# A change to a kernel

A Trainium2 kernel in raw Bass. Each change is traced through the code before it is run; then its result is given, and at the end why.

## The inputs

From the reference program:

~~~python
D_MODEL = 1024
BATCH = 1
SEQ = 512
DEPTH = 2
N_META = 16
MIX_WIDTH = D_MODEL
POOL_WIDTH = MIX_WIDTH // 2
POOL_GROUPS = 4
POOL_GROUP_DIM = POOL_WIDTH // POOL_GROUPS
POOL_WINDOWS = (2, 4, 8, 16)
GLA_WIDTH = MIX_WIDTH - POOL_WIDTH
GLA_HEADS = 4
GLA_KEY_WIDTH = GLA_WIDTH // 2
GLA_DK = GLA_KEY_WIDTH // GLA_HEADS
GLA_DV = GLA_WIDTH // GLA_HEADS
GLA_GATE_RANK = 16
GLA_GATE_TEMP = 16.0
GLA_CHUNK = 64
GLA_PAD = GLA_CHUNK - N_META
D_FF = 2816
IN_PROJ_COLS = POOL_WIDTH + 2 * GLA_KEY_WIDTH + 2 * GLA_WIDTH + GLA_GATE_RANK
DEEPNORM_ALPHA = (2.0 * DEPTH) ** 0.25
DEEPNORM_BETA = (8.0 * DEPTH) ** -0.25
LN_EPS = 1e-5
RMS_EPS = 1e-6
kernel_name = "hymba_pool_gla_macaron_deepnorm"
_drawn_inputs = setup_inputs
def setup_inputs(seed: int = 0) -> dict:
    key = jax.random.key(seed)
    ks = jax.random.split(key, 24)
    f32 = jnp.float32
    def nrm(k, shape, scale):
        return jax.random.normal(k, shape, f32) * scale
    L = DEPTH
    return {
        "x": nrm(ks[0], (BATCH, SEQ, D_MODEL), 1.0),
        "meta_tokens": nrm(ks[1], (N_META, D_MODEL), 1.0),
        "ffn1_w_gate": nrm(ks[2], (L, D_MODEL, D_FF), D_MODEL ** -0.5),
        "ffn1_w_up": nrm(ks[3], (L, D_MODEL, D_FF), D_MODEL ** -0.5),
        "ffn1_w_down": nrm(ks[4], (L, D_FF, D_MODEL), DEEPNORM_BETA * D_FF ** -0.5),
        "ln1_g": 1.0 + nrm(ks[5], (L, D_MODEL), 0.02),
        "ln1_b": nrm(ks[6], (L, D_MODEL), 0.02),
        "w_in": nrm(ks[7], (L, D_MODEL, IN_PROJ_COLS), D_MODEL ** -0.5),
        "w_gate_up": nrm(ks[8], (L, GLA_GATE_RANK, GLA_KEY_WIDTH), GLA_GATE_RANK ** -0.5),
        "b_gate": nrm(ks[9], (L, GLA_KEY_WIDTH), 0.1),
        "w_pool": nrm(ks[10], (L, POOL_GROUPS, POOL_GROUP_DIM, POOL_GROUP_DIM), POOL_GROUP_DIM ** -0.5),
        "pool_scale": 1.0 + nrm(ks[11], (L, POOL_WIDTH), 0.1),
        "gla_norm_g": 1.0 + nrm(ks[12], (L, GLA_WIDTH), 0.02),
        "w_out": nrm(ks[13], (L, MIX_WIDTH, D_MODEL), DEEPNORM_BETA * MIX_WIDTH ** -0.5),
        "ln2_g": 1.0 + nrm(ks[14], (L, D_MODEL), 0.02),
        "ln2_b": nrm(ks[15], (L, D_MODEL), 0.02),
        "ffn2_w_gate": nrm(ks[16], (L, D_MODEL, D_FF), D_MODEL ** -0.5),
        "ffn2_w_up": nrm(ks[17], (L, D_MODEL, D_FF), D_MODEL ** -0.5),
        "ffn2_w_down": nrm(ks[18], (L, D_FF, D_MODEL), DEEPNORM_BETA * D_FF ** -0.5),
        "ln3_g": 1.0 + nrm(ks[19], (L, D_MODEL), 0.02),
        "ln3_b": nrm(ks[20], (L, D_MODEL), 0.02),
    }
def setup_inputs(seed=0):
    import zlib
    import numpy as np
    out = dict(_drawn_inputs(seed))
    spreads = {}
    factors = {'b_gate': 6.077, 'gla_norm_g': 8.0}
    for name, (base, spread) in spreads.items():
        noise = np.random.default_rng([zlib.crc32(name.encode()), seed]).standard_normal(out[name].shape)
        drawn = base * np.exp(spread * noise) if base else spread * noise
        out[name] = __import__('jax').numpy.asarray(drawn.astype(out[name].dtype))
    for name, factor in factors.items():
        out[name] = (out[name] * factor).astype(out[name].dtype)
    return out
~~~

## The kernel

This version passes the check below. Parts that the changes do not touch are left out, as marked.

~~~python
from contextlib import ExitStack
import concourse.bass as bass
from concourse import mybir
F32 = mybir.dt.float32
F32R = mybir.dt.float32r
I32 = mybir.dt.int32
ALU = mybir.AluOpType
ACT = mybir.ActivationFunctionType
P = 128
D = 1024
SEQ = 512
DEPTH = 2
META = 16
T = SEQ + META
HALF = T // 2
KC = D // P
FF = 2816
MT = FF // P
PHASES = ((0, 8), (8, 8), (16, 6))
POOL_W = 512
GROUPS = 4
KEY_W = 256
HEADS = 4
DK = 64
DV = 128
RANK = 16
GATE_TEMP = 16.0
WINDOWS = (2, 4, 8, 16)
ALPHA = (2.0 * DEPTH) ** 0.25
DVE_CENTERS = 4
QUARTERS = 4
RMS_ROWS = HEADS * QUARTERS
LN_EPS = 1e-5
RMS_EPS = 1e-6
SLOTS = 4
RAWS = 2
TILES = 8
PIECE = TILES * P
CH = 128
NCH = SEQ // CH
TAIL = NCH * CH
LEVELS = (64, 32, 16, 8, 4, 2, 1)
FFN_PIECES = 2 * MT + len(PHASES) * KC
MIX_IN = 16
MIX_OUT = 8
LAYER_PIECES = 2 * FFN_PIECES + MIX_IN + MIX_OUT
IN_TILES = (4, 5, 6, 7, 8, 9, 10, 11, 0, 1, 2, 3, 12, 13, 14, 15)
C_LN = 0
C_BG = 48
C_PS = 50
C_GN = 54
C_WP = 64
C_GU = C_WP + GROUPS * P
C_GL = C_GU + KEY_W
C_ALL = C_GL + KC * RANK
CLASSIC = 4
BAND = 4
BLOCK = BAND * P
FAST = MT - CLASSIC
S_ORDER = (1, 3, 2, 4)
V_ORDER = (3, 1, 2, 4)
GROUPS_ORDER = ([("q", 0), ("q", 1), ("k", 0), ("k", 1)] + [("v", h) for h in range(4)]
# ... lines 63 to 65 left out
def gate_piece(l, f, m):
    phase = max(p for p, (m0, _) in enumerate(PHASES) if m0 <= m)
    return l * LAYER_PIECES + (f * (FFN_PIECES + MIX_IN + MIX_OUT) + 2 * m + KC * phase + 1)
def down_piece(l, f, p, mo):
    return l * LAYER_PIECES + (f * (FFN_PIECES + MIX_IN + MIX_OUT) + 2 * sum(PHASES[p]) + KC * p + mo + 1)
def first_piece(l, f):
    return l * LAYER_PIECES + f * (FFN_PIECES + MIX_IN + MIX_OUT)
def fast_index(l, f, m):
    return (2 * l + f) * FAST + m - CLASSIC
def whole(n):
    r = n % LAYER_PIECES
    if FFN_PIECES <= r < FFN_PIECES + MIX_IN + MIX_OUT:
        return True
    r -= 0 if r < FFN_PIECES else FFN_PIECES + MIX_IN + MIX_OUT
    for p, (m0, nm) in enumerate(PHASES):
        at = 2 * m0 + KC * p
        if at <= r < at + 2 * nm:
            return m0 + (r - at) // 2 < CLASSIC
    return True
def stream_ready(l, idx):
    kind, n = GROUPS_ORDER[idx]
    if kind == "w":
        return "pw_acc", l * 4 + (n + 1)
    if kind in "pg":
        done = 4 * (kind == "g") + n // 2
        if n % 2 == 0:
            return "out_acc", l * 8 + (done + 1)
        return "piece_done", l * LAYER_PIECES + (FFN_PIECES + MIX_IN + done + 1)
    base = {"q": 0, "k": 2, "v": 4, "u": 8, "r": 12}[kind]
    return "piece_done", l * LAYER_PIECES + (FFN_PIECES + base + n + 1)
START_ORDER = (("piece", 0), ("x", 0), ("piece", 1), ("piece", 2), ("x", 1), ("x", 2), ("piece", 3),
               ("x", 3), ("x", 4), ("x", 5), ("x", 6), ("x", 7))
START_LOW_ORDER = (("piece", 0), ("piece", 1), ("piece", 2), ("x", 0), ("x", 1), ("x", 2), ("piece", 3),
                   ("x", 3), ("x", 4), ("x", 5), ("x", 6), ("x", 7))
ALL = (0, HALF, 2)
OWN = (META, SEQ, 1)
def halved(span):
    return (span[0], (T - span[0]) // 2, 2)
def stat_blocks(span):
    return (T // 6, 6) if span == ALL else (SEQ // 4, 4)
def build(nc, x_t, stream, params, out_t):
    ctx = ExitStack()
    with ctx:
        def sb(name, shape, dt=F32, where=ctx):
            return where.enter_context(nc.sbuf_tensor(name, shape, dt))
        def sem(name):
            return ctx.enter_context(nc.semaphore(name))
# ... lines 113 to 115 left out
        X = sb("X", [P, KC, T])
# ... lines 117 to 183 left out
        PS = [ctx.enter_context(nc.psum_tensor(f"PS{i}", [P, 2, 512], F32)) for i in range(4)]
        def pair(i, span=ALL):
            return PS[i][:, 0:span[2], 0:span[1]]
        def rank_weights():
            return par[:, C_GL:C_ALL].rearrange("p (k r) -> p k r", r=RANK)
        def halves(ap, span=ALL):
            return ap[:, span[0]:T].rearrange("p (a b) -> p a b", a=span[2])
        def part(i, span, p):
            return PS[i][:, p, 0:halved(span)[1]]
        def tokens(span, p):
            n = halved(span)[1]
            return slice(span[0] + p * n, span[0] + (p + 1) * n)
        def matmul_parts(ps, span):
            first, n, count = span
            return [(PS[ps][:, i, 0:n], slice(first + i * n, first + (i + 1) * n)) for i in range(count)]
# ... lines 199 to 212 left out
        S = {n: sem(n) for n in names}
# ... lines 214 to 218 left out
        LN_PER = 3
        def wait_piece(eng, n):
            eng.wait_ge(lo_done[n % SLOTS], n // SLOTS + 1)
        def wait_raw(eng, n):
            eng.wait_ge(raw_full[n % RAWS], 16 * ((n - SLOTS) // RAWS + 1))
        def wait_stream(eng, l, idx):
            name, value = stream_ready(l, idx)
            eng.wait_ge(S[name], value)
# ... lines 227 to 243 left out
        def _(pool):
            def split(n):
                slot = n % SLOTS
                pool.wait_ge(S["raw_hi"], n + 1)
                nc.gpsimd.tensor_tensor(w_lo[:, slot, :], raw[:, slot % RAWS, :], w_hi[:, slot, :].bitcast(F32),
                                        ALU.subtract).then_inc(lo_done[slot], 1)
            nc.gpsimd.memset(level_mask[:, :, :], 1).then_inc(S["consts"], 1)
            nc.gpsimd.memset(ident_mask[:, :], 0).then_inc(S["consts"], 1)
# ... lines 252 to 270 left out
            for n in range(SLOTS, DEPTH * LAYER_PIECES):
                if whole(n):
                    split(n)
            pool.wait_ge(S["mean_first_copied"], DEPTH * LN_PER)
            pool.wait_ge(S["mean_copied"], DEPTH * LN_PER)
            for k in range(DVE_CENTERS, KC):
                nc.gpsimd.tensor_tensor(X[:, k, META:T], X[:, k, META:T], mean[:, META:T],
                                        ALU.subtract).then_inc(S["pool_centered"], 1)
        @block.tensor
        def _(pe):
            def tile_products(o, tok, slot, t, k, rhs_hi, rhs_lo, first, last):
                hi = w_hi[:, slot, t * P:(t + 1) * P]
                lo = w_lo[:, slot, t * P:(t + 1) * P]
                nc.tensor.matmul(o, hi, rhs_hi[:, k, tok], start=first, stop=False)
                nc.tensor.matmul(o, hi, rhs_lo[:, k, tok], start=False, stop=False)
                return nc.tensor.matmul(o, lo, rhs_hi[:, k, tok], start=False, stop=last)
# ... lines 287 to 289 left out
                def with_high(j, o, tok):
                    nc.tensor.matmul(o, hi[j], x_hi[:, k, tok], start=k == 0, stop=False)
                    nc.tensor.matmul(o, lo[j], x_hi[:, k, tok], start=False, stop=False)
# ... lines 293 to 314 left out
            def product(ps, slot, rhs_hi, rhs_lo, n, t0=0, span=ALL):
                for k in range(n):
                    for o, tok in matmul_parts(ps, span):
                        m = tile_products(o, tok, slot, t0 + k, k, rhs_hi, rhs_lo, k == 0, k == n - 1)
                return m
            def last_product(ps, slot, rhs_hi, rhs_lo, n, t0, span):
                for p, (o, tok) in enumerate(matmul_parts(ps, halved(span))):
                    for k in range(n):
                        m = tile_products(o, tok, slot, t0 + k, k, rhs_hi, rhs_lo, k == 0, k == n - 1)
                    m.then_inc(S["acc_first" if p == 0 else "piece_done"], 1)
            def fast_product(o, hi, lo, rhs_hi, rhs_lo, start, stop):
                for k in range(BAND):
                    w = slice(k * P, (k + 1) * P)
                    nc.tensor.matmul(o, hi[:, w], rhs_hi[:, k, :], start=start and k == 0, stop=False,
                                     skip_group_check=True)
                    nc.tensor.matmul(o, hi[:, w], rhs_lo[:, k, :], start=False, stop=False, skip_group_check=True)
                    m = nc.tensor.matmul(o, lo[:, w], rhs_hi[:, k, :], start=False, stop=stop and k == BAND - 1,
                                         skip_group_check=True)
                return m
# ... lines 334 to 345 left out
                def mixed(j):
                    return v_hi[:, j - 1, :, 0:n], v_lo[:, j - 1, :, 0:n]
                def summed(j):
                    pe.wait_ge(S["s_lo_done"], 4 * i + j)
                    return s_hi[:, j - 1, :], s_lo[:, j - 1, :]
# ... lines 351 to 364 left out
            def ffn(l, f, span):
                F22, FP, FD = l * 44 + 22 * f, first_piece(l, f), l * 32 + 16 * f
                LN = l * LN_PER + 2 * f
# ... lines 368 to 412 left out
            def ln_stats(LN, span):
                n_tok, blocks = stat_blocks(span)
                def columns(bank, sums, p):
                    for c in range(p * blocks // 2, (p + 1) * blocks // 2):
                        tok = slice(span[0] + c * n_tok, span[0] + (c + 1) * n_tok)
                        m = nc.tensor.matmul(PS[0][0:n_tok, bank, c:c + 1], sums[:, tok], ones_mean[:, 0:1],
                                             start=True, stop=True)
                    return m
                def spread_mean(p):
                    return nc.tensor.matmul(part(1, span, p), ones_mean[:, :], sum_x[:, tokens(span, p)],
                                            start=True, stop=True)
                def spread_rstd(p):
                    return nc.tensor.matmul(part(3, span, p), ones[0:n_tok, :], diag[0:n_tok, tokens(span, p)],
                                            start=True, stop=True)
# ... lines 427 to 432 left out
                columns(1, sum_sq, 0)
                spread_mean(0).then_inc(S["mean_first"], 1)
                pe.wait_ge(S["s1_done"], LN * 7 + 7)
                columns(0, sum_x, 1).then_inc(S["mean_acc"], 1)
                pe.wait_ge(S["s2_done"], LN * 7 + 7)
                columns(1, sum_sq, 1).then_inc(S["msq_acc"], 1)
                pe.wait_ge(S["resid_done"], LN * KC + KC)
                spread_mean(1).then_inc(S["mean_spread"], 1)
                pe.wait_ge(S["diag_first"], LN + 1)
                spread_rstd(0).then_inc(S["rstd_first"], 1)
                pe.wait_ge(S["diag_done"], LN + 1)
                spread_rstd(1).then_inc(S["rstd_spread"], 1)
            def group_free(l, idx):
                kind, n = GROUPS_ORDER[idx]
                at = {"q": ("qkv_evac", 8, n), "k": ("qkv_evac", 8, 2 + n), "v": ("qkv_evac", 8, 4 + n),
                      "u": ("u_evac", 4, n), "w": ("w_evac", 4, n), "r": ("sr_evac", 4, n),
                      "p": ("wop_evac", 8, n)}.get(kind)
                if kind == "g":
                    pe.wait_ge(S["resid_done"], l * 24 + (8 + n + 1))
                else:
                    pe.wait_ge(S[at[0]], l * at[1] + (at[2] + 1))
            def mixer(l, span):
                FP = l * LAYER_PIECES + FFN_PIECES
                LN = l * LN_PER + 1
# ... lines 457 to 467 left out
                def project(idx, span=ALL):
                    wait_piece(pe, FP + pieces[0])
                    group_free(l, idx - 2)
                    product(idx % 2, pieces[0] % 4, x_hi, x_lo, KC, span=span).then_inc(S["piece_done"], 1)
                    pieces[0] += 1
                def pool_product(idx, g):
                    pe.wait_ge(S["pool_done"], l * 4 + (g + 1))
                    group_free(l, idx - 2)
                    for half in range(2):
                        m = nc.tensor.matmul(PS[idx % 2][:, half, 0:HALF], par[:, C_WP + g * P:C_WP + (g + 1) * P],
                                             ft[:, g % 2, half * HALF:(half + 1) * HALF], start=True, stop=True)
                    m.then_inc(S["pw_acc"], 1)
                def gate_logits():
                    pe.wait_ge(S["glr_done"], l + 1)
                    for t in range(2):
                        for half in range(2):
                            m = nc.tensor.matmul(PS[2 + t][:, half, 0:HALF],
                                                 par[0:2 * RANK, C_GU + t * P:C_GU + (t + 1) * P],
                                                 glr[:, half * HALF:(half + 1) * HALF], start=True, stop=True)
                        m.then_inc(S["z_acc"], 1)
                def rows(h):
                    return slice((h % 2) * DK, (h % 2 + 1) * DK)
                def by_row_tiles():
                    return [(2 * hp + odd, c) for hp in range(2) for c in range(NCH) for odd in range(2)]
                def even_tails(product):
                    product(0)
                    product(2).then_inc(S["row_sync"], 1)
                def odd_tails(product):
                    product(1)
                    return product(3)
                def diagonal():
                    pe.wait_ge(S["qkv_evac"], l * 8 + 4)
                    pe.wait_ge(S["zb_done"], l * 2 + 2)
                    for h, c in by_row_tiles():
                        tok = slice(c * CH, (c + 1) * CH)
                        m = nc.tensor.matmul(PS[2 + h % 2][:, h // 2, tok], qk[rows(h), 2 + h // 2, tok],
                                             qk[rows(h), h // 2, tok], start=True, stop=True)
                    m.then_inc(S["diag_acc"], 1)
                def tail_diagonal(h):
                    return nc.tensor.matmul(PS[3][0:META, 0, place(h) * META:(place(h) + 1) * META],
                                            qk[rows(h), 2 + h // 2, TAIL:T], qk[rows(h), h // 2, TAIL:T],
                                            start=True, stop=True)
                def v_transpose(h):
                    pe.wait_ge(S["qkv_evac"], l * 8 + (4 + h + 1))
                    if h > 0:
                        pe.wait_ge(S["v_tok_done"], l * 4 + h)
                        pe.wait_ge(S["v_tail_done"], l * 4 + h)
                    for c in range(NCH):
                        nc.tensor.transpose(PS[3][:, 1, c * CH:(c + 1) * CH], ft[:, h % 2, c * CH:(c + 1) * CH], ident[:, :])
                    nc.tensor.transpose(PS[3][0:META, 0, 256:256 + DV], ft[:, h % 2, TAIL:T],
                                        ident[:, :]).then_inc(S["vtr_acc"], 1)
                def k_transpose(t):
                    pe.wait_ge(S["kdec_done"], l + 1)
                    if t == 0:
                        pe.wait_ge(S["v_tok_done"], l * 4 + 4)
                    else:
                        pe.wait_ge(S["kd_tok_done"], l * 2 + 1)
                    for c in range(NCH):
                        m = nc.tensor.transpose(PS[3][:, 1, c * CH:(c + 1) * CH], kdec[:, t, c * CH:(c + 1) * CH], ident[:, :])
                    m.then_inc(S["ktr_acc"], 1)
# ... lines 528 to 537 left out
                    def tail_level(h):
                        return nc.tensor.matmul(PS[3][0:META, 0, place(h) * 8:(place(h) + 1) * 8],
                                                kt[rows(h), i % 2, h // 2, TAIL:T], qt[rows(h), i % 2, h // 2, 256:264],
                                                start=True, stop=True)
# ... lines 542 to 551 left out
                def chunk_updates(t):
                    pe.wait_ge(S["kd_tok_done"], l * 2 + 2)
                    if t == 1:
                        pe.wait_ge(S["s_done"], l * 2 + 1)
                    pe.wait_ge(S["consts_dve"], 1)
                    for h in (2 * t, 2 * t + 1):
                        for c in range(NCH):
                            m = nc.tensor.matmul(PS[3][rows(h), 1, c * DV:(c + 1) * DV], kd_tok[:, t, c, rows(h)],
                                                 v_tok[:, h, c, :], start=True, stop=True)
                    m.then_inc(S["u_acc"], 1)
# ... lines 562 to 579 left out
                def mean_squares():
                    pe.wait_ge(S["osq_done"], l * 4 + 4)
                    pe.wait_ge(S["o_done"], l * 4 + 4)
                    for h in range(HEADS):
                        for q in range(QUARTERS):
                            row = h * QUARTERS + q
                            tok = slice(first + q * n_quarter, first + (q + 1) * n_quarter)
                            m = nc.tensor.matmul(PS[2][0:RMS_ROWS, 0, 0:n_quarter],
                                                 rms_comb[:, RMS_ROWS - 1 - row:2 * RMS_ROWS - 1 - row],
                                                 ex[:, h, tok], start=row == 0, stop=row == RMS_ROWS - 1)
                    m.then_inc(S["ms_acc"], 1)
                def spread_rms(h):
                    pe.wait_ge(S["masks"], 1)
                    pe.wait_ge(S["rms_inv"], l + 1)
                    if h >= 2:
                        pe.wait_ge(S["o_scaled"], l * 4 + (h - 1))
                    for q in range(QUARTERS):
                        row = h * QUARTERS + q
                        bank, at = divmod(q * n_quarter, span[1])
                        m = nc.tensor.matmul(PS[2 + h % 2][:, bank, at:at + n_quarter],
                                             ident[0:RMS_ROWS, row:row + 1].to_broadcast([RMS_ROWS, P]),
                                             rms_rows[:, 0:n_quarter], start=True, stop=True)
                    m.then_inc(S["rms_spread"], 1)
                def out_product(idx, mo, part, rhs_hi, rhs_lo):
                    piece = MIX_IN + part * 4 + mo // 2
                    if mo % 2 == 0:
                        wait_piece(pe, FP + piece)
                    group_free(l, idx - 2)
                    if part == 1 and mo == KC - 1:
                        last_product(idx % 2, piece % 4, rhs_hi, rhs_lo, 4, 4, span)
                        return
                    m = product(idx % 2, piece % 4, rhs_hi, rhs_lo, 4, 4 * (mo % 2), span)
                    m.then_inc(S["out_acc" if mo % 2 == 0 else "piece_done"], 1)
# ... lines 613 to 655 left out
                def pool_part(mo):
                    out_product(20 + mo, mo, 0, yp_hi, yp_lo)
# ... lines 658 to 675 left out
            def layer(l, span):
                ffn(l, 0, ALL)
                ln_stats(l * LN_PER, ALL)
                mixer(l, span)
                ln_stats(l * LN_PER + 1, span)
                ffn(l, 1, span)
                ln_stats(l * LN_PER + 2, span)
# ... lines 683 to 686 left out
        def _(act):
            def silu_of(m, F22, layout):
                nc.scalar.activation(halves(silu, layout), pair(2 * (m % 2), layout), ACT.Silu).then_inc(S["silu_done"], 1)
            def h_high(m, m0, F22, span):
                act.wait_ge(S["prod_done"], F22 + (m + 1))
                nc.scalar.activation(h_hi[:, m - m0, span[0]:T], prod[:, span[0]:T], ACT.Copy).then_inc(S["h_hi_done"], 1)
            def v_high(l, f, j, n):
                act.wait_ge(S["v_sum_done"], 4 * (2 * l + f) + V_ORDER.index(j) + 1)
                nc.scalar.activation(v_hi[:, j - 1, :, 0:n], v_sum[:, j - 1, :, 0:n], ACT.Copy).then_inc(S["v_hi_done"], 1)
            def sum_high(i, j):
                act.wait_ge(S["s_sum_done"], 4 * i + S_ORDER.index(j) + 1)
                if i > 0:
                    act.wait_ge(S[("p5_acc", "p6_acc", "p7_acc", "p3_acc")[j - 1]], i)
                nc.scalar.activation(s_hi[:, j - 1, :], s_sum[:, j - 1, :], ACT.Copy).then_inc(S["s_hi_done"], 1)
            def high_part(n, part):
                act.wait_ge(S["piece_done"], n - SLOTS + 1)
                wait_raw(act, n)
                nc.scalar.activation(w_hi[:, n % SLOTS, part], raw[:, n % RAWS, part], ACT.Copy).then_inc(S["raw_hi"], 1)
            def up_high(n):
                high_part(n, slice(BLOCK, 2 * BLOCK))
# ... lines 707 to 778 left out
            def high(l, n):
                if n >= LAYER_PIECES and type(l) is int and l == DEPTH - 1:
                    return
                act.wait_ge(S["piece_done"], l * LAYER_PIECES + (n - SLOTS + 1))
                act.wait_ge(raw_full[n % RAWS], l * (16 * LAYER_PIECES // RAWS) + 16 * ((n - SLOTS) // RAWS + 1))
                nc.scalar.activation(w_hi[:, n % SLOTS, :], raw[:, n % RAWS, :], ACT.Copy).then_inc(S["raw_hi"], 1)
            def squares(l, r, n, per_piece, span):
                LN = l * LN_PER + r
                act.wait_ge(S["consts_dve"], 1)
                nc.scalar.activation(warm[:, 1:2], warm[:, 0:1], ACT.Sqrt).then_inc(S["warm_done"], 1)
                for k in range(KC):
                    if k == KC - 1:
# ... lines 791 to 793 left out
                        nc.scalar.activation(sq[:, k % 2, tok], X[:, k, tok], ACT.Square).then_inc(S["sq_first"], 1)
                        tok = tokens(span, 1)
                    else:
                        tok = slice(span[0], T)
# ... lines 798 to 804 left out
            def norm(l, r, n, span, final=False):
                LN = l * LN_PER + r
                act.wait_ge(S["par_loaded"], l * 16 + 16)
                def copy_mean(p):
                    return nc.scalar.activation(mean[:, tokens(span, p)], part(1, span, p), ACT.Copy)
                act.wait_ge(S["mean_first"], LN + 1)
                copy_mean(0).then_inc(S["mean_first_copied"], 1)
                act.wait_ge(S["var_done"], LN + 1)
                n_tok, blocks = stat_blocks(span)
                nc.scalar.activation(col_std[0:n_tok, 0:blocks], col_var[0:n_tok, 0:blocks], ACT.Sqrt)\
                    .then_inc(S["std_done"], 1)
                act.wait_ge(S["mean_spread"], LN + 1)
                copy_mean(1).then_inc(S["mean_copied"], 1)
                g = C_LN + 16 * r
                def affine(out, k, tok):
                    normed = X[:, k, tok] if final else xhat[:, k % 2, tok]
                    return nc.scalar.activation(out[:, k, tok], normed, ACT.Identity, bias=par[:, g + 8 + k:g + 9 + k],
                                                scale=par[:, g + k:g + k + 1])
                for k in range(KC):
                    tok = slice(span[0], T)
                    if k == 0:
                        act.wait_ge(S["xhat_first"], LN + 1)
                        if not final:
                            affine(x_hi, 0, tokens(span, 0)).then_inc(S["x_hi_first"], 1)
                            tok = tokens(span, 1)
                    act.wait_ge(S["xhat_done"], LN * KC + (k + 1))
                    if not final:
                        affine(x_hi, k, tok).then_inc(S["x_hi_done"], 1)
                    affine(X, k, slice(span[0], T)).then_inc(S["x_full_done"], 1)
                    if k == 0:
                        high(l, n + SLOTS)
            def mixer(l, span):
                def evac(idx, out, scale=1.0):
                    wait_stream(act, l, idx)
                    nc.scalar.activation(halves(out), pair(idx % 2), ACT.Copy, scale=scale).then_inc(S["qkv_evac"], 1)
                def exp_of(i):
                    act.wait_ge(S["arg_done"], l * 8 + (i + 2))
                    e = ex[:, 2 * (i % 2):2 * (i % 2) + 2, :] if LEVELS[i] <= META // 2 else \
                        ex[:, 2 * (i % 2):2 * (i % 2) + 2, 0:SEQ]
                    nc.scalar.activation(e, e, ACT.Exp, scale=1.0 / GATE_TEMP).then_inc(S["exp_done"], 1)
                def v_to_tokens(h):
                    act.wait_ge(S["vtr_acc"], l * 4 + (h + 1))
                    nc.scalar.activation(v_tok[:, h, :, :].rearrange("p c d -> p (c d)"), PS[3][:, 1, :],
                                         ACT.Copy).then_inc(S["v_tok_done"], 1)
                def k_to_tokens(t):
                    act.wait_ge(S["ktr_acc"], l * 2 + (t + 1))
                    nc.scalar.activation(kd_tok[:, t, :, :].rearrange("p c d -> p (c d)"), PS[3][:, 1, :],
                                         ACT.Copy).then_inc(S["kd_tok_done"], 1)
# ... lines 853 to 860 left out
                for t in range(2):
                    act.wait_ge(S["z_acc"], l * 2 + (t + 1))
                    nc.scalar.activation(halves(bcum[:, t, :]), pair(2 + t), ACT.Identity,
                                         bias=par[:, C_BG + t:C_BG + t + 1]).then_inc(S["zb_done"], 1)
                act.wait_ge(S["abs_done"], l + 1)
# ... lines 866 to 900 left out
                for h, idx in enumerate((15, 17, 18, 19)):
                    wait_stream(act, l, idx)
                    nc.scalar.activation(halves(s_r[:, h, :], span), pair(idx % 2, span), ACT.Silu).then_inc(S["sr_evac"], 1)
                    high(l, n0 + 12 + h)
                for h in range(HEADS):
                    act.wait_ge(S["o_done"], l * 4 + (h + 1))
                    nc.scalar.activation(ex[:, h, :], qk[:, h, :], ACT.Square).then_inc(S["osq_done"], 1)
                def o_high(h):
                    act.wait_ge(S["o_fin"], l * 4 + (h + 1))
                    nc.scalar.activation(x_hi[:, h, span[0]:T], qk[:, h, span[0]:T], ACT.Copy).then_inc(S["o_hi_done"], 1)
# ... lines 911 to 938 left out
            def layer(l, span):
                ffn(l, 0, ALL)
                norm(l, 0, FFN_PIECES - 1, ALL)
                mixer(l, span)
                norm(l, 1, FFN_PIECES + MIX_IN + MIX_OUT - 1, span)
                ffn(l, 1, span)
                norm(l, 2, LAYER_PIECES - 1, span, final=span == OWN)
            for l in range(DEPTH - 1):
                layer(l, ALL)
# ... lines 948 to 951 left out
        def _(dve):
            V = nc.vector
            def product_of(m, F22, layout, scale):
                V.scalar_tensor_tensor(out=halves(prod, layout), in0=pair(2 * (m % 2) + 1, layout), scalar=scale,
                                       in1=halves(silu, layout), op0=ALU.mult, op1=ALU.mult).then_inc(S["prod_done"], 1)
            def h_low(m, m0, F22, span):
                dve.wait_ge(S["h_hi_done"], F22 + (m + 1))
                V.tensor_tensor(h_lo[:, m - m0, span[0]:T], prod[:, span[0]:T], h_hi[:, m - m0, span[0]:T].bitcast(F32),
                                ALU.subtract).then_inc(S["h_lo_done"], 1)
            def fast_prod(l, f, m, F22, span):
                dve.wait_ge(S["silu_done"], F22 + (m + 1))
                dve.wait_ge(S["piece_done"], gate_piece(l, f, m) + 1)
                dve.wait_ge(S["c22_done"], fast_index(l, f, m) + 1)
                dve.wait_ge(S["h_lo_done"], F22 + m)
                product_of(m, F22, halved(span), -0.5)
            def v_sums(l, f, span, js):
                n = halved(span)[1]
                early, late = tokens(span, 0), tokens(span, 1)
                b11, b12 = X[:, 0:BAND, early], X[:, 0:BAND, late]
                b21, b22 = X[:, BAND:KC, early], X[:, BAND:KC, late]
                at = 4 * (2 * l + f)
                v = [v_sum[:, j, :, 0:n] for j in range(4)]
                for j in js:
                    if j == 3:
                        x = V.tensor_tensor(v[2], b22, b12, ALU.subtract)
                    elif j == 1:
                        x = V.tensor_tensor(v[0], b11, b12, ALU.subtract)
                    elif j == 2:
                        dve.wait_ge(S["v_sum_done"], at + 1)
                        x = V.scalar_tensor_tensor(out=v[1], in0=v[2], scalar=-1.0, in1=b11, op0=ALU.mult, op1=ALU.subtract)
                    else:
                        dve.wait_ge(S["v_sum_done"], at + 3)
                        x = V.scalar_tensor_tensor(out=v[3], in0=v[1], scalar=-1.0, in1=b21, op0=ALU.mult, op1=ALU.subtract)
                    x.then_inc(S["v_sum_done"], 1)
            def v_low(l, f, span, j):
                n = halved(span)[1]
                dve.wait_ge(S["v_hi_done"], 4 * (2 * l + f) + V_ORDER.index(j) + 1)
                V.tensor_tensor(v_lo[:, j - 1, :, 0:n], v_sum[:, j - 1, :, 0:n], v_hi[:, j - 1, :, 0:n].bitcast(F32),
                                ALU.subtract).then_inc(S["v_lo_done"], 1)
            def w_sums(i, gate, js):
                low, high = slice(0, BLOCK), slice(BLOCK, 2 * BLOCK)
                g, u = raw[:, gate % RAWS, :], raw[:, (gate + 1) % RAWS, :]
                for j in js:
# ... lines 995 to 1008 left out
                    x.then_inc(S["s_sum_done"], 1)
            def raw_low(n, part):
                dve.wait_ge(S["raw_hi"], n + 1)
                V.tensor_tensor(w_lo[:, n % SLOTS, part], raw[:, n % RAWS, part], w_hi[:, n % SLOTS, part].bitcast(F32),
                                ALU.subtract).then_inc(lo_done[n % SLOTS], 1)
            def sum_low(i, j):
                dve.wait_ge(S["s_hi_done"], 4 * i + j)
                V.tensor_tensor(s_lo[:, j - 1, :], s_sum[:, j - 1, :], s_hi[:, j - 1, :].bitcast(F32),
                                ALU.subtract).then_inc(S["s_lo_done"], 1)
            def pair_low(gate):
                raw_low(gate, slice(0, 2 * BLOCK))
                raw_low(gate + 1, slice(BLOCK, 2 * BLOCK))
            def ffn(l, f, span):
                F22, FP = l * 44 + 22 * f, first_piece(l, f)
                n = halved(span)[1]
                piece = 0
                v_sums(l, f, span, (3, 1))
                for p, (m0, nm) in enumerate(PHASES):
# ... lines 1027 to 1079 left out
                    if p == len(PHASES) - 1:
                        if f == 0:
                            dve.wait_ge(S["par_loaded"], l * 16 + 16)
                            dve.wait_ge(S["rank_hi_done"], l + 1)
                            V.tensor_tensor(w_rank[:, :, RANK:2 * RANK], rank_weights(),
                                            w_rank[:, :, 0:RANK].bitcast(F32), ALU.subtract).then_inc(S["rank_lo_done"], 1)
                        resid(l * LN_PER + 2 * f, lambda mo: ("piece_done", down_piece(l, f, p, mo)), 4, span)
                        break
                    i = fast_index(l, f, m0 + nm)
                    nxt = FP + piece + KC
                    for mo in range(KC):
                        dve.wait_ge(S["piece_done"], down_piece(l, f, p, mo))
                        if p == 0:
                            V.scalar_tensor_tensor(out=halves(X[:, mo, :], span), in0=halves(X[:, mo, :], span), scalar=ALPHA,
                                                   in1=pair(mo % 4, span), op0=ALU.mult, op1=ALU.add).then_inc(S["down_evac"], 1)
                        else:
                            dve.wait_ge(S["down_evac"], l * 32 + 16 * f + 8)
                            V.tensor_tensor(halves(X[:, mo, :], span), halves(X[:, mo, :], span), pair(mo % 4, span),
                                            ALU.add).then_inc(S["down_evac"], 1)
                        if mo == 4:
# ... lines 1100 to 1110 left out
            def resid(LN, ready, pairs, span):
                tok = slice(span[0], T)
                def add_square(k):
                    dve.wait_ge(S["sq_done"], LN * KC + (k + 1))
                    if k == 1:
                        V.tensor_tensor(sum_sq[:, tok], sq[:, 0, tok], sq[:, 1, tok], ALU.add).then_inc(S["s2_done"], 1)
                    elif k > 1:
                        dve.wait_ge(S["s2_done"], LN * 7 + (k - 1))
                        V.tensor_tensor(sum_sq[:, tok], sum_sq[:, tok], sq[:, k % 2, tok], ALU.add).then_inc(S["s2_done"], 1)
                for mo in range(KC - 1):
                    name, value = ready(mo)
                    dve.wait_ge(S[name], value)
                    V.tensor_tensor(halves(X[:, mo, :], span), halves(X[:, mo, :], span), pair(mo % pairs, span),
                                    ALU.add).then_inc(S["resid_done"], 1)
                    if mo >= 1:
                        add_square(mo - 1)
                        dve.wait_ge(S["resid_done"], LN * KC + (mo + 1))
                        if mo > 1:
                            dve.wait_ge(S["s1_done"], LN * 7 + (mo - 1))
                        V.tensor_tensor(sum_x[:, tok], X[:, 0, tok] if mo == 1 else sum_x[:, tok], X[:, mo, tok],
                                        ALU.add).then_inc(S["s1_done"], 1)
                add_square(KC - 2)
                k = KC - 1
                dve.wait_ge(S["s1_done"], LN * 7 + 6)
                for p in range(2):
                    h = tokens(span, p)
                    if p == 0:
                        dve.wait_ge(S["acc_first"], LN + 1)
                    else:
                        name, value = ready(k)
                        dve.wait_ge(S[name], value)
                    V.tensor_tensor(X[:, k, h], X[:, k, h], part(k % pairs, span, p), ALU.add)\
                        .then_inc(S["resid_done" if p else "resid_first"], 1)
                    dve.wait_ge(S["resid_done" if p else "resid_first"], LN * KC + KC if p else LN + 1)
                    V.tensor_tensor(sum_x[:, h], sum_x[:, h], X[:, k, h], ALU.add).then_inc(S["s1_done" if p else "s1_first"], 1)
                    dve.wait_ge(S["s2_done"], LN * 7 + 6)
                    dve.wait_ge(S["sq_done" if p else "sq_first"], LN * KC + KC if p else LN + 1)
                    V.tensor_tensor(sum_sq[:, h], sum_sq[:, h], sq[:, k % 2, h], ALU.add)\
                        .then_inc(S["s2_done" if p else "s2_first"], 1)
            def norm(LN, span, final=False):
                n_tok, blocks = stat_blocks(span)
                tok = slice(span[0], T)
                def center(k, h=tok):
                    out = X[:, k, h] if final else xhat[:, k % 2, h]
                    return V.tensor_tensor(out, X[:, k, h], mean[:, h], ALU.subtract)
                def scale_first(p):
                    h = tokens(span, p)
                    x = X[:, 0, h] if final else xhat[:, 0, h]
                    return V.tensor_tensor(x, x, part(3, span, p), ALU.mult)
                def scale(k):
                    x = halves(X[:, k, :] if final else xhat[:, k % 2, :], halved(span))
                    V.tensor_tensor(x, x, pair(3, halved(span)), ALU.mult).then_inc(S["xhat_done"], 1)
                def diagonals(p):
                    n = blocks // 2
                    return V.tensor_tensor(diag[0:n_tok, tokens(span, p)].rearrange("p (c i) -> p c i", i=n_tok),
                                           ident[0:n_tok, 0:n_tok].rearrange("p (o i) -> p o i", o=1)
                                           .to_broadcast([n_tok, n, n_tok]),
                                           col_rstd[0:n_tok, p * n:(p + 1) * n].rearrange("p (c o) -> p c o", o=1)
                                           .to_broadcast([n_tok, n, n_tok]), ALU.mult)
                dve.wait_ge(S["mean_acc"], LN + 1)
                V.tensor_copy(col_mean[0:n_tok, 0:blocks], PS[0][0:n_tok, 0, 0:blocks]).then_inc(S["mean_done"], 1)
                dve.wait_ge(S["mean_done"], LN + 1)
                V.tensor_tensor(col_mean_sq[0:n_tok, 0:blocks], col_mean[0:n_tok, 0:blocks], col_mean[0:n_tok, 0:blocks],
                                ALU.mult).then_inc(S["mean_sq_done"], 1)
                dve.wait_ge(S["mean_sq_done"], LN + 1)
                dve.wait_ge(S["msq_acc"], LN + 1)
                V.scalar_tensor_tensor(out=col_var[0:n_tok, 0:blocks], in0=PS[0][0:n_tok, 1, 0:blocks], scalar=LN_EPS,
                                       in1=col_mean_sq[0:n_tok, 0:blocks], op0=ALU.add, op1=ALU.subtract)\
                    .then_inc(S["var_done"], 1)
                dve.wait_ge(S["mean_first_copied"], LN + 1)
                center(0, tokens(span, 0)).then_inc(S["centered_first"], 1)
                dve.wait_ge(S["std_done"], LN + 1)
                V.reciprocal(col_rstd[0:n_tok, 0:blocks], col_std[0:n_tok, 0:blocks]).then_inc(S["rstd_done"], 1)
                dve.wait_ge(S["masks"], 1)
                dve.wait_ge(S["rstd_done"], LN + 1)
                diagonals(0).then_inc(S["diag_first"], 1)
                diagonals(1).then_inc(S["diag_done"], 1)
                dve.wait_ge(S["mean_copied"], LN + 1)
                center(0, tokens(span, 1)).then_inc(S["centered"], 1)
                if final:
                    for k in range(1, DVE_CENTERS):
                        center(k).then_inc(S["centered"], 1)
                dve.wait_ge(S["rstd_first"], LN + 1)
                dve.wait_ge(S["centered_first"], LN + 1)
                scale_first(0).then_inc(S["xhat_first"], 1)
                dve.wait_ge(S["rstd_spread"], LN + 1)
                dve.wait_ge(S["centered"], LN * KC + 1)
                scale_first(1).then_inc(S["xhat_done"], 1)
                if final:
                    for k in range(1, KC):
                        if k < DVE_CENTERS:
                            dve.wait_ge(S["centered"], LN * KC + (k + 1))
                        else:
                            dve.wait_ge(S["pool_centered"], k - DVE_CENTERS + 1)
                        scale(k)
                    return
                def lo(k):
                    dve.wait_ge(S["x_full_done"], LN * KC + (k + 1))
                    V.tensor_tensor(x_lo[:, k, tok], X[:, k, tok], x_hi[:, k, tok].bitcast(F32),
                                    ALU.subtract).then_inc(S["x_lo_done"], 1)
                center(1).then_inc(S["centered"], 1)
                for k in range(1, KC):
                    dve.wait_ge(S["centered"], LN * KC + (k + 1))
                    scale(k)
                    lo(k - 1)
                    if k < KC - 1:
                        center(k + 1).then_inc(S["centered"], 1)
                lo(KC - 1)
            def mixer(l, span):
                tok = slice(span[0], T)
                pair_exp = [ex[:, 0:2, :], ex[:, 2:4, :]]
                steps = {"pool": 0, "kq": 0, "arg": 0}
                def step(name, total, ins):
                    steps[name] = steps.get(name, 0) + 1
                    ins.then_inc(S[name], 1)
                    dve.wait_ge(S[name], l * total + steps[name])
                dve.wait_ge(S["glr_acc"], l + 1)
                V.tensor_copy(halves(glr[:, :]), PS[2][0:2 * RANK, :, 0:HALF]).then_inc(S["glr_done"], 1)
                V.memset(acc_a[:, :, :, :], 0.0).then_inc(S["acc_zero"], 1)
                dve.wait_ge(S["zb_done"], l * 2 + 2)
                V.scalar_tensor_tensor(out=ex[:, 0:2, :], in0=bcum[:, :, :], scalar=-1.0, in1=bcum[:, :, :],
                                       op0=ALU.mult, op1=ALU.max).then_inc(S["abs_done"], 1)
                dve.wait_ge(S["ln_done"], l + 1)
                step("b_step", 2, V.scalar_tensor_tensor(out=bcum[:, :, :], in0=bcum[:, :, :], scalar=0.0,
                                                         in1=ex[:, 0:2, :], op0=ALU.min, op1=ALU.subtract))
                step("b_step", 2, V.tensor_tensor_scan(bcum[:, 0, :], chunk_mask[:, :], bcum[:, 0, :], 0.0,
                                                       ALU.mult, ALU.add))
# ... lines 1238 to 1240 left out
                def chunks(ap, n=CH, upto=SEQ):
                    return ap[:, :, 0:upto].rearrange("p t (c i) -> p t c i", i=n)
                b4 = chunks(bcum)
                for t in range(2):
                    i = V.tensor_tensor(chunks(pair_exp[1])[:, t], b4[:, t, :, CH - 1:CH].to_broadcast([P, NCH, CH]),
                                        b4[:, t], ALU.subtract)
                    i.then_inc(S["arg_done"] if t == 1 else S["arg_step"], 1)
                dve.wait_ge(S["exp_done"], l * 9 + 1)
# ... lines 1249 to 1251 left out
                def arguments(i):
                    s = LEVELS[i]
                    upto = T if s <= META // 2 else SEQ
                    e = chunks(pair_exp[i % 2], 2 * s, upto)
                    b = chunks(bcum, 2 * s, upto)
                    nb = upto // (2 * s)
                    for t in range(2):
                        ref = b[:, t, :, s - 1:s].to_broadcast([P, nb, s])
                        V.tensor_tensor(e[:, t, :, 0:s], ref, b[:, t, :, 0:s], ALU.subtract).then_inc(S["arg_step"], 1)
                        x = V.tensor_tensor(e[:, t, :, s:2 * s], b[:, t, :, s:2 * s], ref, ALU.subtract)
                        x.then_inc(S["arg_step"] if t == 0 else S["arg_done"], 1)
                def decayed(i):
# ... lines 1264 to 1298 left out
                def v_tail_copy(h):
                    dve.wait_ge(S["vtr_acc"], l * 4 + (h + 1))
                    V.tensor_copy(v_tail[:, h, :], PS[3][0:META, 0, 256:256 + DV]).then_inc(S["v_tail_done"], 1)
                def pool_windows(g, idx):
                    u = ft[:, g % 2, :]
                    wait_stream(dve, l, idx)
                    if g < 2:
                        dve.wait_ge(S["vtr_acc"], l * 4 + (g + 3))
                    V.tensor_copy(halves(u), pair(idx % 2)).then_inc(S["u_evac"], 1)
                    dve.wait_ge(S["u_evac"], l * 4 + (g + 1))
                    src = u
# ... lines 1310 to 1316 left out
                    step("pool_step", 14, V.tensor_tensor(src[:, 0:w], src[:, 0:w], inv_count[:, 0:w], ALU.mult))
                    V.tensor_tensor(u[:, 0:w], src[:, 0:w], u[:, 0:w], ALU.subtract).then_inc(S["arg_step"], 1)
                    V.scalar_tensor_tensor(out=u[:, w:T], in0=src[:, w:T], scalar=1.0 / w, in1=u[:, w:T],
                                           op0=ALU.mult, op1=ALU.subtract).then_inc(S["pool_done"], 1)
                    dve.wait_ge(S["pool_done"], l * 4 + (g + 1))
                def pool_out(g, idx):
                    wait_stream(dve, l, idx)
                    ps_scale = par[:, C_PS + g:C_PS + g + 1]
                    V.tensor_scalar(halves(yp_hi[:, g, :]), pair(idx % 2), ps_scale, None, ALU.mult).then_inc(S["wsplit_step"], 1)
                    V.tensor_scalar(halves(win[:, 0, :]), pair(idx % 2), ps_scale, None, ALU.mult).then_inc(S["wsplit_step"], 1)
                    dve.wait_ge(S["wsplit_step"], l * 8 + (2 * g + 2))
                    V.tensor_tensor(yp_lo[:, g, :], win[:, 0, :], yp_hi[:, g, :].bitcast(F32),
                                    ALU.subtract).then_inc(S["w_evac"], 1)
                    dve.wait_ge(S["masks"], 1)
                    dve.wait_ge(S["w_evac"], l * 4 + (g + 1))
                def states(t):
                    dve.wait_ge(S["u_acc"], l * 2 + (t + 1))
                    step("s_step", 6, V.tensor_copy(state[:, t, 0, :], PS[3][:, 1, 0:DV]))
                    for c in range(1, NCH):
                        x = V.scalar_tensor_tensor(out=state[:, t, c, :], in0=state[:, t, c - 1, :],
                                                   scalar=elast[:, t, c:c + 1], in1=PS[3][:, 1, c * DV:(c + 1) * DV],
                                                   op0=ALU.mult, op1=ALU.add)
                        if c < NCH - 1:
                            step("s_step", 6, x)
                    x.then_inc(S["s_done"], 1)
                def take_o(h):
                    dve.wait_ge(S["o_acc"], l * 4 + (h + 1))
                    V.tensor_copy(qk[:, h, 0:SEQ], PS[2 + h % 2][:, 0, :]).then_inc(S["arg_step"], 1)
                    V.tensor_copy(qk[:, h, TAIL:T], PS[2 + h % 2][:, 1, 0:META]).then_inc(S["o_done"], 1)
                def finish_o(h):
                    dve.wait_ge(S["rms_spread"], l * 4 + (h + 1))
                    V.tensor_tensor(halves(qk[:, h, :], span), halves(qk[:, h, :], span), pair(2 + h % 2, span),
                                    ALU.mult).then_inc(S["o_scaled"], 1)
                    dve.wait_ge(S["o_scaled"], l * 4 + (h + 1))
                    V.scalar_tensor_tensor(out=qk[:, h, tok], in0=qk[:, h, tok], scalar=par[:, C_GN + h:C_GN + h + 1],
                                           in1=s_r[:, h, tok], op0=ALU.mult, op1=ALU.mult).then_inc(S["o_fin"], 1)
                def split_o(h):
                    dve.wait_ge(S["o_hi_done"], l * 4 + (h + 1))
                    V.tensor_tensor(x_lo[:, h, tok], qk[:, h, tok], x_hi[:, h, tok].bitcast(F32),
                                    ALU.subtract).then_inc(S["o_lo_done"], 1)
                def take_pool_part(mo):
                    idx = 20 + mo
                    wait_stream(dve, l, idx)
                    V.scalar_tensor_tensor(out=halves(X[:, mo, :], span), in0=halves(X[:, mo, :], span), scalar=ALPHA,
                                           in1=pair(idx % 2, span), op0=ALU.mult, op1=ALU.add).then_inc(S["wop_evac"], 1)
                dve.wait_ge(S["masks"], 1)
                dve.wait_ge(S["diag_acc"], l + 1)
# ... lines 1364 to 1447 left out
            for kind, n in START_LOW_ORDER:
                if kind == "piece":
                    dve.wait_ge(S["raw_hi"], n + 1)
                    V.tensor_tensor(w_lo[:, n, :], raw_first[:, n, :], w_hi[:, n, :].bitcast(F32),
                                    ALU.subtract).then_inc(lo_done[n], 1)
                else:
                    if n == 0:
                        dve.wait_ge(S["x_hi_first"], 1)
                    dve.wait_ge(S["x_hi_done"], n + 1)
                    V.tensor_tensor(x_lo[:, n, :], X[:, n, :], x_hi[:, n, :].bitcast(F32),
                                    ALU.subtract).then_inc(S["x_lo_done"], 1)
            dve.wait_ge(S["consts_dve"], 1)
            for n in range(SLOTS):
                wait_piece(dve, n)
            def layer(l, span):
                ffn(l, 0, ALL)
                norm(l * LN_PER, ALL)
                mixer(l, span)
                norm(l * LN_PER + 1, span)
                ffn(l, 1, span)
                norm(l * LN_PER + 2, span, final=span == OWN)
            for l in range(DEPTH - 1):
                layer(l, ALL)
            layer(DEPTH - 1, OWN)
def place(h):
    return 2 * (h % 2) + h // 2
def tiles(w):
    k, m = w.shape
    return w.reshape(k // 128, 128, m // 128, 128).transpose(2, 1, 0, 3)
def kernel(x, meta_tokens, ffn1_w_gate, ffn1_w_up, ffn1_w_down, ln1_g, ln1_b, w_in, w_gate_up, b_gate, w_pool,
# ... lines 1478 to 1481 left out
    A = np.asarray
# ... lines 1483 to 1486 left out
    for l in range(DEPTH):
        for f, (wg, wu, wd) in enumerate(((ffn1_w_gate, ffn1_w_up, ffn1_w_down), (ffn2_w_gate, ffn2_w_up, ffn2_w_down))):
# ... lines 1489 to 1496 left out
            if f == 0:
                stream[n:n + MIX_IN] = tiles(A(w_in)[l][:, :16 * P])[list(IN_TILES)]
                n += MIX_IN
                wo = tiles(A(w_out)[l])
                for part in range(2):
                    for mo in range(0, KC, 2):
                        stream[n, :, 0:4] = wo[mo, :, 4 * part:4 * part + 4]
                        stream[n, :, 4:8] = wo[mo + 1, :, 4 * part:4 * part + 4]
                        n += 1
        for r, (g, b) in enumerate(((ln1_g, ln1_b), (ln2_g, ln2_b), (ln3_g, ln3_b))):
# ... lines 1507 to 1517 left out
    aps = [nc.dram_tensor(name, a.shape, F32, kind="ExternalInput").ap() for name, a in arrays.items()]
    out = nc.dram_tensor("out_t", (D, SEQ), F32, kind="ExternalOutput").ap()
# ... lines 1520 to 1523 left out
~~~

## The check

Each version is built for the chip and then run in the instruction-level simulator with its race detector on. The run must end, and the outputs must be finite and agree with the reference within bounds. A version can fail by a data race, a semaphore race, a deadlock, NaN or inf, wrong values, a read of memory that it has not written, or a refusal by the build. The simulator fills memory that was never written with NaN and refuses most reads of bytes that still belong to an earlier tile. The race detector takes semaphore waits and drains, with what follows from them, as order. Queue order serves between TensorE's matmuls and transposes, except in the row-tile case below; on another engine it does not order a compute instruction's write after an earlier compute instruction's read, whatever the distance. It also counts as data races, when nothing orders them, two engines on one PSUM bank and 32-partition quadrant, reads included; two matmuls from different row tiles of one tiling mode into one bank and quadrant; and two Pool instructions in which different Q7 cores both read or both write the same 16 partitions, the cores being counted from each operand's start partition. A wait on an engine's compute instruction covers its earlier compute instructions. Most reads of SBUF or PSUM bytes last written under another tensor's name are refused, padding included.

## Change 1, to the kernel above

~~~diff
--- before.py
+++ after.py
@@ -1153,6 +1153,14 @@
                 def center(k, h=tok):
                     out = X[:, k, h] if final else xhat[:, k % 2, h]
                     return V.tensor_tensor(out, X[:, k, h], mean[:, h], ALU.subtract)
+                def center_first(p):
+                    h = tokens(span, p)
+                    if final:
+                        return V.tensor_tensor(X[:, 0, h], X[:, 0, h], part(1, span, p), ALU.subtract)
+                    return center(0, h)
+                def center_spread(k):
+                    x = halves(X[:, k, :], halved(span))
+                    return V.tensor_tensor(x, x, pair(1, halved(span)), ALU.subtract)
                 def scale_first(p):
                     h = tokens(span, p)
                     x = X[:, 0, h] if final else xhat[:, 0, h]
@@ -1178,7 +1186,7 @@
                                        in1=col_mean_sq[0:n_tok, 0:blocks], op0=ALU.add, op1=ALU.subtract)\
                     .then_inc(S["var_done"], 1)
                 dve.wait_ge(S["mean_first_copied"], LN + 1)
-                center(0, tokens(span, 0)).then_inc(S["centered_first"], 1)
+                center_first(0).then_inc(S["centered_first"], 1)
                 dve.wait_ge(S["std_done"], LN + 1)
                 V.reciprocal(col_rstd[0:n_tok, 0:blocks], col_std[0:n_tok, 0:blocks]).then_inc(S["rstd_done"], 1)
                 dve.wait_ge(S["masks"], 1)
@@ -1186,10 +1194,10 @@
                 diagonals(0).then_inc(S["diag_first"], 1)
                 diagonals(1).then_inc(S["diag_done"], 1)
                 dve.wait_ge(S["mean_copied"], LN + 1)
-                center(0, tokens(span, 1)).then_inc(S["centered"], 1)
+                center_first(1).then_inc(S["centered"], 1)
                 if final:
                     for k in range(1, DVE_CENTERS):
-                        center(k).then_inc(S["centered"], 1)
+                        center_spread(k).then_inc(S["centered"], 1)
                 dve.wait_ge(S["rstd_first"], LN + 1)
                 dve.wait_ge(S["centered_first"], LN + 1)
                 scale_first(0).then_inc(S["xhat_first"], 1)
~~~

### Trace

1. The diff, hunk by hunk.
 - Hunk 1 adds `center_first(p)`: with `final`, in-place X[:, 0, h] minus `part(1, span, p)` (PS[1], bank p); otherwise `center(0, h)`. It also adds `center_spread(k)`: in-place X[:, k, :] minus `pair(1, halved(span))` (PS[1], both banks).
 - Hunk 2 routes the first half of k = 0 through `center_first(0)`, still incrementing `centered_first`.
 - Hunk 3 routes the second half of k = 0 through `center_first(1)`, and k = 1..3 of the final norm through `center_spread(k)`; both increment `centered`.
 - No semaphore, allocation or wait is added or removed.

2. Non-final norms. `center_first(p)` returns `center(0, h)` with h = tokens(span, p), which is the expression it replaced. `center_spread` is called only under `if final:`. LN = 0, 1, 2, 3 and 4 therefore issue the same instructions as before. Only LN = 5 (l = 1, r = 2, span OWN) changes.

3. Shapes at LN = 5. OWN = (16, 512, 1), so `halved(span)` = (16, (528 − 16)//2, 2) = (16, 256, 2). `tokens(span, 0)` is 16:272 and `tokens(span, 1)` is 272:528. `part(1, span, p)` is PS[1][:, p, 0:256], so both operands of `center_first` are [128, 256]. For `center_spread`, `halves` gives X[:, k, 16:528] as [128, 2, 256], and `pair(1, ...)` is PS[1][:, 0:2, 0:256], also [128, 2, 256]. Block a = 0 holds tokens 16..271 and meets bank 0; a = 1 holds 272..527 and meets bank 1.

4. Does PS[1] hold the mean of those same tokens? The producer is `nc.tensor.matmul(part(1, span, p), ones_mean[:, :], sum_x[:, tokens(span, p)]`. It writes 256 columns in bank p from the same token slice, on all 128 partitions, with start=True. ACT's `copy_mean(p)` is a plain Copy of that part into `mean[:, tokens(span, p)]`. The subtrahend thus is the value that was copied, before the copy. The sign is unchanged: in0 is X, in1 is the mean, the operator is subtract. The declared dtype of `mean` is left out, but the PSUM source is the fp32 original and loses nothing against it.

5. Operand legality. Each new instruction has one SBUF input, one PSUM input and an SBUF output. The Trainium skill's PSUM page allows VectorE one tensor input from PSUM and makes a second read as zeros; here there is exactly one. All start at partition 0, so the quadrant rules are met. The two-bank access steps 512 fp32 elements along the free dimension inside the [128, 2, 512] tensor, so it neither leaves the tensor nor steps partitions.

6. Is the read of bank 0 in `center_first(0)` ordered after its producer? PE: `spread_mean(0).then_inc(S["mean_first"], 1)`. ACT: `act.wait_ge(S["mean_first"], LN + 1)`, value 6, then `copy_mean(0)` increments `mean_first_copied`. DVE waits for `mean_first_copied` at 6. That wait covers both the matmul through ACT's wait and ACT's completed read. Write-to-read order and the ACT/DVE bank conflict close on that line.

7. What does PE do while DVE reads bank 0? After `spread_mean(0)`, the printed lines run `columns(0, sum_x, 1)` and `columns(1, sum_sq, 1)` into PS[0], then `spread_mean(1)` into PS[1] bank 1, then `spread_rstd` into PS[3]. PS[i] is [128, 2, 512] fp32, 4 KiB per partition, and four of these fill 16 KiB, so the index 0/1 is a physical bank. `spread_mean(1)` can coincide with `center_first(0)`, but in another bank. The lines left out of `ln_stats` come before `columns(1, sum_sq, 0)`, hence before `spread_mean(0)` in TensorE's order; the same skill page says MATMULs complete in program order. No conflict in bank 0.

8. Bank 1, and bank 0 again, in `center_first(1)` and `center_spread(1..3)`. PE increments `mean_spread`; ACT waits for 6, runs `copy_mean(1)` and increments `mean_copied`. DVE waits for `mean_copied` at 6 before `center_first(1)`, and the three `center_spread` instructions follow that wait. ACT's reads of both banks are then finished, since the wait covers ACT's earlier instructions. `spread_mean(1)` is finished too. Does ACT touch PS[1] later? In the printed final `norm` it runs `affine` on X, SBUF to SBUF, and `high(l, n + SLOTS)` has no PSUM operand. No bank conflict arises.

9. Could PE overwrite PS[1] before `center_spread(3)` has read it? This is a new, longer life for the banks. At LN = 5 the calls are `ffn(l, 1, span)` then `ln_stats(l * LN_PER + 2, span)`, the last in the last layer. After `spread_mean(1)` only `spread_rstd(0)` and `spread_rstd(1)` follow, both to PS[3]. No later layer reuses the bank, so no release semaphore is owed. Had the PSUM read been used in earlier norms, the following ffn would have mattered; step 2 rules this out.

10. X writes. k = 0 writes the same halves as the old final `center`, and k = 1..3 the same columns 16:528. Reads of X by ACT's squares: the instruction positions and waits before the writes are the old ones, and ACT's mean copies come after the squares in layer order (`ffn` then `norm`; some lines left out). Pool handles k = 4..7 only, with `mean` still filled by both copies and its waits intact. No overlap with k = 0..3.

11. In-place readers on DVE. `scale_first(0)` waits for `centered_first` at 6. `scale_first(1)` waits for `centered` at 5·8 + 1 = 41. `scale(1)` waits for 42, `scale(2)` for 43 and `scale(3)` for 44. The prior five norms give 8 each, 40 in all, and this norm adds 1 + 3, reaching 44. Each wait matches the corresponding `then_inc`, so a same-engine read-after-write is covered and no wait starves. `center_spread` reads and writes the same elements elementwise, with equal patterns.

12. DVE's neighbours: `diagonals` writes `diag` and does not touch PS[1]; `scale_first` reads PS[3] under `rstd_first` and `rstd_spread`. Within this norm nothing writes PS[1] from DVE. Those hazards close.

13. Weighing. No fault was found. The riskiest new access is the two-bank read in `center_spread(k)`, against ACT's copy out of the same banks and PE's `spread_mean(1)`; `dve.wait_ge(S["mean_copied"], LN + 1)` closes both, and the final norm leaves no later writer of PS[1]. The values equal the former ones. The forecast is a pass.

Verdict before the run: it passes the check (chance of passing: 96 in 100).

### Result

The version passed the check. It also gave the right result on a Trainium2 chip.

## Why change 1 passed

A near version failed with a data race:

~~~text
PsumBankConflict: PSUM bank conflict (core 0): DVE READ(PS1) and the earlier Activation READ(PS1) both use PSUM bank 2, partitions 0-31, and nothing orders them: the earlier instruction is Activation instruction #1272 and engine DVE is only synchronized with Activation instructions through #1271.
Prior Instruction I-19751 : ACT Activation wait:S[mean_first]>=6 out=[dt.float32@mean_set+16:[[528, 128], [1, 256]]] in=[dt.float32@PS1_set:[[1024, 128], [1, 256]], 0, 1, 0] func=ActivationFunctionType.Copy  update:S[mean_first_copied]++1
[cut]
~~~

From that version to this one:

~~~diff
--- before.py
+++ after.py
@@ -1186,5 +1186,5 @@
                                        in1=col_mean_sq[0:n_tok, 0:blocks], op0=ALU.add, op1=ALU.subtract)\
                     .then_inc(S["var_done"], 1)
-                dve.wait_ge(S["mean_first" if final else "mean_first_copied"], LN + 1)
+                dve.wait_ge(S["mean_first_copied"], LN + 1)
                 center_first(0).then_inc(S["centered_first"], 1)
                 dve.wait_ge(S["std_done"], LN + 1)
@@ -1194,5 +1194,5 @@
                 diagonals(0).then_inc(S["diag_first"], 1)
                 diagonals(1).then_inc(S["diag_done"], 1)
-                dve.wait_ge(S["mean_spread" if final else "mean_copied"], LN + 1)
+                dve.wait_ge(S["mean_copied"], LN + 1)
                 center_first(1).then_inc(S["centered"], 1)
                 if final:
~~~

The change moves the final norm's mean subtraction for k = 0 to 3 from SBUF `mean` to PS[1], which ACT also reads in `copy_mean(p)`. The place most easily broken is the pair of DVE and ACT reads of one PSUM bank and quadrant: read against read counts, by the stated check and by the Trainium skill's PSUM page.

Two waits keep them apart. `dve.wait_ge(S["mean_first_copied"], LN + 1)` holds `center_first(0)` until ACT's copy out of bank 0 of PS[1] has completed. `dve.wait_ge(S["mean_copied"], LN + 1)` does the same for bank 1, ahead of `center_first(1)` and every `center_spread(k)`.

The near version waited on `mean_first` and `mean_spread` in the final norm. Those are PE's increments: they order the matmul before both readers, but not the readers against each other. Its message names ACT instruction I-19751, which waits `S[mean_first]>=6`, reads PS1 and increments `mean_first_copied`. DVE was synchronized only through #1271, one short of #1272. The DVE instruction is cut from the message; it is likely `center_first(0)`. The matching conflict in bank 1 was not shown by a run.

After the copies, PE's only printed writes in that last norm go to PS[3], so PS[1] has no later writer.

The trace in hindsight. The forecast was right, and for the right cause. Steps 6 and 8 decided it: they name ACT's completed read, not only the matmul, as what the two `_copied` waits cover, which is the pair in the near version's message. Recounted: LN = 5 gives waits at 6; `centered` stands at 40 before this norm, then 41 to 44; 256 columns per half; PS[1] bank 0 is bank 2 of the eight, as the message says. Steps 7 and 10 touch left-out lines of `ln_stats` and the squares; the pass settles both doubts for the simulator, and the chip run gave the right result.

To carry over. When a VectorE operand is moved from an SBUF copy to the PSUM bank that ScalarE copies from, check that VectorE's read and ScalarE's copy are ordered against each other (here by VectorE's wait on the copy), not merely each after the matmul, because two engines' reads of one bank and quadrant also conflict when nothing orders them.
